# A change to a kernel

A Trainium2 kernel in Tile for eight cores. Each change is traced through the code before it is run; then its result is given, and at the end why.

## The inputs

From the reference program:

~~~python
D_MODEL = 1024
BATCH = 1
SEQ = 1024
DEPTH = 1
MEM_LEN = 256
MIX_WIDTH = D_MODEL
GDN_HEADS = 4
GDN_HEAD_DIM = 128
GDN_WIDTH = GDN_HEADS * GDN_HEAD_DIM
CFM_WIDTH = MIX_WIDTH - GDN_WIDTH
GDN_SHORT_CONV = 4
CHUNK = 64
CFM_KERNEL = 31
XATTN_HEADS = 4
XATTN_HEAD_DIM = D_MODEL // XATTN_HEADS
D_FF = 2816
FFN_CONV = 3
EPS = 1e-6
IN_COLS = 4 * GDN_WIDTH + 2 * GDN_HEADS + 2 * CFM_WIDTH
kernel_name = "hybrid_gdn_conformer_xattn_convffn"
_drawn_inputs = setup_float32
def setup_float32(seed: int = 0) -> dict:
    key = jax.random.key(0)
    ks = jax.random.split(key, 24)
    f32 = jnp.float32
    def nrm(k, shape, scale):
        return jax.random.normal(k, shape, f32) * scale
    x = nrm(ks[0], (BATCH, SEQ, D_MODEL), 1.0)
    mem = nrm(ks[1], (BATCH, MEM_LEN, D_MODEL), 1.0)
    norm_g = 1.0 + nrm(ks[2], (DEPTH, 6, D_MODEL), 0.05)
    w_in = nrm(ks[3], (DEPTH, D_MODEL, IN_COLS), D_MODEL ** -0.5)
    gdn_conv_w = nrm(ks[4], (DEPTH, GDN_SHORT_CONV, 3 * GDN_WIDTH), GDN_SHORT_CONV ** -0.5)
    gdn_a_log = jnp.log(jax.random.uniform(ks[5], (DEPTH, GDN_HEADS), f32, 1.0, 16.0))
    dt = jnp.exp(jax.random.uniform(ks[6], (DEPTH, GDN_HEADS), f32,
                                    math.log(1e-3), math.log(1e-1)))
    gdn_dt_bias = dt + jnp.log(-jnp.expm1(-dt))
    gdn_norm_g = 1.0 + nrm(ks[7], (DEPTH, GDN_HEAD_DIM), 0.05)
    cfm_dw_w = nrm(ks[8], (DEPTH, CFM_KERNEL, CFM_WIDTH), CFM_KERNEL ** -0.5)
    cfm_dw_b = nrm(ks[9], (DEPTH, CFM_WIDTH), 0.02)
    cfm_ln_g = 1.0 + nrm(ks[10], (DEPTH, CFM_WIDTH), 0.05)
    cfm_ln_b = nrm(ks[11], (DEPTH, CFM_WIDTH), 0.02)
    w_out = nrm(ks[12], (DEPTH, MIX_WIDTH, D_MODEL), MIX_WIDTH ** -0.5)
    mem_norm_g = 1.0 + nrm(ks[13], (DEPTH, D_MODEL), 0.05)
    xa_w_q = nrm(ks[14], (DEPTH, D_MODEL, D_MODEL), D_MODEL ** -0.5)
    xa_w_kv = nrm(ks[15], (DEPTH, D_MODEL, 2 * D_MODEL), D_MODEL ** -0.5)
    xa_w_o = nrm(ks[16], (DEPTH, D_MODEL, D_MODEL), D_MODEL ** -0.5)
    ffn_w_up = nrm(ks[17], (DEPTH, D_MODEL, 2 * D_FF), D_MODEL ** -0.5)
    ffn_conv_w = nrm(ks[18], (DEPTH, FFN_CONV, 2 * D_FF), FFN_CONV ** -0.5)
    ffn_conv_b = nrm(ks[19], (DEPTH, 2 * D_FF), 0.02)
    ffn_w_down = nrm(ks[20], (DEPTH, D_FF, D_MODEL), D_FF ** -0.5)
    return {"x": x, "mem": mem, "norm_g": norm_g, "w_in": w_in, "gdn_conv_w": gdn_conv_w,
            "gdn_a_log": gdn_a_log, "gdn_dt_bias": gdn_dt_bias, "gdn_norm_g": gdn_norm_g,
            "cfm_dw_w": cfm_dw_w, "cfm_dw_b": cfm_dw_b, "cfm_ln_g": cfm_ln_g, "cfm_ln_b": cfm_ln_b,
            "w_out": w_out, "mem_norm_g": mem_norm_g, "xa_w_q": xa_w_q, "xa_w_kv": xa_w_kv,
            "xa_w_o": xa_w_o, "ffn_w_up": ffn_w_up, "ffn_conv_w": ffn_conv_w,
            "ffn_conv_b": ffn_conv_b, "ffn_w_down": ffn_w_down}
def setup_float32(seed=0):
    import zlib
    import numpy as np
    out = dict(_drawn_inputs(seed))
    spreads = {}
    factors = {'cfm_ln_b': 4.841, 'ffn_conv_b': 4.067}
    for name, (base, spread) in spreads.items():
        noise = np.random.default_rng([zlib.crc32(name.encode()), seed]).standard_normal(out[name].shape)
        drawn = base * np.exp(spread * noise) if base else spread * noise
        out[name] = __import__('jax').numpy.asarray(drawn.astype(out[name].dtype))
    for name, factor in factors.items():
        out[name] = (out[name] * factor).astype(out[name].dtype)
    return out
def setup_inputs():
    return {k: jnp.asarray(v).astype(jnp.bfloat16) for k, v in setup_float32(0).items()}
~~~

## The kernel

This version passes the check below. Parts that the changes do not touch are left out, as marked.

~~~python
import ml_dtypes
import numpy as np
import concourse.bass as bass
from concourse import mybir
from concourse.libnrt import PhysicalAddress, get_dma_mask_from_physical, logical_to_physical_core_id
AF = mybir.ActivationFunctionType
ALU = mybir.AluOpType
AX = mybir.AxisListType
BF = mybir.dt.bfloat16
F32 = mybir.dt.float32
G8 = [list(range(8))]
EPS = 1e-6
NEG = -30000.0
def input_shard_spec():
    return {}
def _const_bf():
    i = np.arange(128)
    blocks = [np.eye(128)]
    blocks.append(np.where(i[None, :] >= i[:, None], 0.0, NEG))
    for lv in range(7):
        s = 1 << lv
        same = (i[:, None] // (2 * s)) == (i[None, :] // (2 * s))
        lower = ((i[None, :] // s) % 2 == 1) & ((i[:, None] // s) % 2 == 0)
        m = (same & lower).astype(np.float64)
        blocks.append(-m if lv == 0 else m)
    return np.concatenate(blocks, axis=1).astype(ml_dtypes.bfloat16)
def _const_f32():
    i = np.arange(128)
    return np.concatenate([np.eye(128), (i[:, None] <= i[None, :]) * 1.0], axis=1).astype(np.float32)
def _const_core():
    t = np.zeros((8, 128, 2), np.float32)
    for c in range(8):
        t[c, :, 0] = 1.0 if c >= 4 else 0.0
        t[c, :, 1] = 1.0 if c >= 1 else 0.0
    return t
def kernel(tc, ins, outs):
# ... lines 37 to 49 left out
    V, S, P, T = nc.vector, nc.scalar, nc.gpsimd, nc.tensor
    D = nc.sync.dma_start
    DA = nc.scalar.dma_start
    import contextlib
    es = contextlib.ExitStack()
    with es:
        cst = es.enter_context(tc.sbuf_pool(name="cst", bufs=1))
        mid = es.enter_context(tc.sbuf_pool(name="mid", bufs=1))
        wp = es.enter_context(tc.sbuf_pool(name="wp", bufs=1))
# ... lines 59 to 63 left out
        def mkps(pool, tag):
            def f(dt=F32):
                n = (512 if dt == F32 else 1024)
                return pool.tile([128, n], dt, name="ps" + tag, tag=tag)
            return f
        psP, psC, psN, psS, psF = mkps(pP, "P"), mkps(pC, "C"), mkps(pN, "N"), mkps(pS, "S"), mkps(pF, "F")
        s_send = mid.tile([128, 128], BF, name="s_send")
        s_recv = mid.tile([128, 8, 128], BF, name="s_recv")
        o_send = mid.tile([128, 8, 128], BF, name="o_send")
        o_recv = mid.tile([128, 8, 128], BF, name="o_recv")
        kv_send = mid.tile([128, 512], BF, name="kv_send")
        kv_all = mid.tile([128, 8, 512], BF, name="kv_all")
        hl_send = mid.tile([128, 16], BF, name="hl_send")
        hl_recv = mid.tile([128, 8, 16], BF, name="hl_recv")
# ... lines 78 to 84 left out
        cb = cst.tile([128, 9 * 128], BF, name="cb")
        cf = cst.tile([128, 256], F32, name="cf")
        cm = cst.tile([128, 2], F32, name="cm")
# ... lines 88 to 93 left out
        dgc2 = wp.tile([128, 2, 31, 128], BF, name="dgc2", tag="C")
        w_q = wp.tile([128, 8, 1024], BF, name="w_q", tag="B")
        w_out = wp.tile([128, 8, 1024], BF, name="w_out", tag="A")
        epool = tc.sbuf_pool(name="early", bufs=1)
        ep = epool.__enter__()
        w_cfm = ep.tile([128, 8, 1024], BF, name="w_cfm")
        w_a = ep.tile([128, 8, 512], BF, name="w_a")
        w_ab = ep.tile([128, 8, 8], BF, name="w_ab")
        xt = [ep.tile([128, 1024], BF, name=f"xt{n}", tag="xt", bufs=4) for n in range(4)]
        xh = ep.tile([32, 1024], BF, name="xh")
        rows1 = ep.tile([124, 128], BF, name="rows1")
        rows2 = ep.tile([12, 128], BF, name="rows2")
        rowsg = ep.tile([8, 128], BF, name="rowsg")
        rows2b = ep.tile([37, 128], BF, name="rows2b")
        rows3 = ep.tile([88, 128], BF, name="rows3")
        rows4 = ep.tile([88, 128], BF, name="rows4")
        memt = [ep.tile([128, 1024], BF, name=f"memt{m}", tag="xt", bufs=4) for m in range(2)]
        w_kv = ep.tile([128, 8, 256], BF, name="w_kv")
        dt_b = ep.tile([128, 8], BF, name="dt_b")
        wa_v = w_in[:, :, 0:2048].rearrange("p k (b c) -> p k b c", b=4)
        wa_t = w_a[:].rearrange("p k (b c) -> p k b c", b=4)
        def load_wa(k0, k1, b0, b1):
            for b in range(b0, b1):
                D(out=wa_t[:, k0:k1, b, :], in_=wa_v[:, k0:k1, b, bass.ds(hd_s * 128, 128)])
        warm = cst.tile([128, 1], F32, name="warm")
# ... lines 119 to 121 left out
        D(out=xt[0][:], in_=x[bass.ds(hf_s * 512, 128), :])
        D(out=cm[:], in_=cmd[bass.ds(pid_s, 1)].rearrange("a p f -> (a p) f"))
        D(out=xh[:], in_=x[bass.ds(hf_s * 480, 32), :])
# ... lines 125 to 134 left out
        D(out=dt_b[:, 0:4], in_=ins["gdn_a_log"][0:1, :].to_broadcast([128, 4]))
        D(out=dt_b[:, 4:8], in_=ins["gdn_dt_bias"][0:1, :].to_broadcast([128, 4]))
        D(out=cf[:], in_=cfd[:, :])
        D(out=cb[:, 128:], in_=cbd[:, 128:])
        D(out=rows1[:], in_=ins["cfm_dw_w"][0].rearrange("t (b p) -> (t b) p", p=128))
        for kk in range(4):
            D(out=w_cfm[:, 2 * kk:2 * kk + 2, :], in_=w_in[:, 2 * kk:2 * kk + 2, 2056:3080])
        load_wa(0, 8, 3, 4)
        D(out=rows2b[0:4, :], in_=ins["cfm_dw_b"][0].rearrange("(a p) -> a p", p=128))
        D(out=rows2b[4:8, :], in_=ins["cfm_ln_g"][0].rearrange("(a p) -> a p", p=128))
        D(out=rows2b[8:12, :], in_=ins["cfm_ln_b"][0].rearrange("(a p) -> a p", p=128))
        D(out=rows2b[12:20, :], in_=ng[2].rearrange("(a p) -> a p", p=128))
        D(out=rows2b[20:28, :], in_=ng[4].rearrange("(a p) -> a p", p=128))
        D(out=rows2b[28:36, :], in_=ins["mem_norm_g"][0].rearrange("(a p) -> a p", p=128))
        D(out=rows2b[36:37, :], in_=ins["gdn_norm_g"][0:1, :])
# ... lines 150 to 152 left out
        D(out=w_kv[:, :, 0:128], in_=wkv[:, :, bass.ds(pid_s * 128, 128)])
        D(out=w_kv[:, :, 128:256], in_=wkv[:, :, bass.ds(pid_s * 128 + 1024, 128)])
        xres = mid.tile([128, 1024], BF, name="xres", tag="xres")
        g1b = mid.tile([128, 1024], BF, name="g1b")
        g3b = mid.tile([128, 1024], BF, name="g3b")
        g5b = mid.tile([128, 1024], BF, name="g5b")
# ... lines 159 to 161 left out
        wxo_v = ins["xa_w_o"][0].rearrange("(k p) c -> p k c", p=128)
        for kk in (2, 3, 0, 1):
            D(out=w_out[:, 2 * kk:2 * kk + 2, :], in_=wo_v[:, 2 * kk:2 * kk + 2, :])
        D(out=xres[:], in_=x[bass.ds(pid_s * 128, 128), :])
        D(out=g1b[:], in_=ng[1:2, :].to_broadcast([128, 1024]))
        for kk in range(4):
            D(out=w_q[:, 2 * kk:2 * kk + 2, :], in_=wq_v[:, 2 * kk:2 * kk + 2, :])
        D(out=g3b[:], in_=ng[3:4, :].to_broadcast([128, 1024]))
        D(out=g5b[:], in_=ng[5:6, :].to_broadcast([128, 1024]))
        D(out=rows3[:], in_=fcw[0:88, :])
        D(out=rows4[0:44, :], in_=fcw[88:132, :])
        D(out=rows4[44:88, :], in_=ins["ffn_conv_b"][0].rearrange("(a p) -> a p", p=128))
        ones_b = cst.tile([128, 128], BF, name="ones_b")
        P.memset(ones_b[:], 1.0)
        ones_f = cst.tile([128, 128], F32, name="ones_f")
        P.memset(ones_f[:], 1.0)
        mhalf = cst.tile([128, 8], F32, name="mhalf")
        P.memset(mhalf[:], -0.5)
        P.memset(o_send[:], 0.0)
        cnt = [0]
        last_pow = [None]
        def rstd(ss, n, inv, pool, parts=128, eps=EPS):
            cnt[0] += 1
            t = pool.tile([128, n], F32, name=f"rs{cnt[0]}")
            V.tensor_scalar(t[:parts], ss, inv, eps, ALU.mult, ALU.add)
            r = pool.tile([128, n], F32, name=f"rr{cnt[0]}")
            last_pow[0] = P.tensor_tensor(r[:parts], t[:parts], mhalf[:parts, 0:n], ALU.pow)
            return r
        def prstd(ss, pool, parts=128):
            cnt[0] += 1
            r = pool.tile([128, 1], F32, name=f"rp{cnt[0]}")
            V.tensor_scalar_add(r[:parts], ss, EPS)
            r2 = pool.tile([128, 1], F32, name=f"rq{cnt[0]}")
            P.tensor_tensor(r2[:parts], r[:parts], mhalf[:parts, 0:1], ALU.pow)
            return r2
        def to_cols(rows, nrow, name, pool, psn):
            p = psn(BF)
            n = nrow
            T.transpose(p[:, 0:nrow], rows[0:nrow, :], cb[0:nrow, 0:nrow])
            t = pool.tile([128, n], F32, name=name)
            V.tensor_copy(t[:], p[:, 0:nrow])
            return t
        def keep_warm(after, n):
            p = psN()
            with tc.issue_after(after.ins):
                for _ in range(n):
                    T.matmul(p[:], ident, cb[:, 0:512], start=True, stop=True)
        g0 = cst.tile([128, 8], F32, name="g0")
        xT = ep.tile([128, 8, 544], BF, name="xT")
        junk = ep.tile([128, 1024], BF, name="junk")
        ssx = ep.tile([128, 8], F32, name="ssx")
        def diag(dst, col, n, w):
            src_ = col if n is None else col[:, :, None].to_broadcast([128, n, w])
            pat = [[-1, w]] if n is None else [[0, n], [-1, w]]
            return P.affine_select(dst, src_, pattern=pat, compare_op=ALU.is_equal, fill=0.0, base=0, channel_multiplier=1)
        def norm_T(src, parts, col, dst_lo, mask=None, dve_sq=False):
# ... lines 218 to 224 left out
            dr = ep.tile([128, 128], BF, name="drx", tag="drx", bufs=2)
# ... lines 226 to 247 left out
        dgq = ep.tile([128, 12, 128], BF, name="dgq")
        diag(dgq[:], pr2, 12, 128)
        zT = ep.tile([128, 3, 516], BF, name="zT")
        qkvT = ep.tile([128, 3, 4, 128], BF, name="qkvT")
# ... lines 252 to 257 left out
        dwwb = ep.tile([128, 31, 4], BF, name="dwwb")
# ... lines 259 to 264 left out
        zab = ep.tile([128, 4, 8], F32, name="zab")
        V.tensor_copy(zab[:], pabv)
        zz = ep.tile([128, 2, 4], F32, name="zz")
# ... lines 268 to 270 left out
        sc = ep.tile([128, 2, 4], F32, name="sc")
        V.scalar_tensor_tensor(sc[:], zz[:], -1.0, zz[:], ALU.mult, ALU.min)
        ee = ep.tile([128, 2, 4], F32, name="ee")
        S.activation(ee[:], sc[:], AF.Exp)
        na = ep.tile([128, 4], F32, name="na")
        S.activation(na[:], dt_b[:, 0:4], AF.Exp)
        ll = ep.tile([128, 2, 4], F32, name="ll")
        S.activation(ll[:], ee[:], AF.Ln, bias=ones_f[:, 0:1])
        gneg = ep.tile([128, 4], F32, name="gneg")
        lnb = ep.tile([128, 4], F32, name="lnb")
# ... lines 281 to 286 left out
        gcl = ep.tile([128, 2, 4], F32, name="gcl")
        V.tensor_copy(gcl[:], pgc[:, 0:8].rearrange("p (a n) -> p a n", a=2))
        vx = ep.tile([128, 5, 4], F32, name="vx")
        ngc = ep.tile([128, 4], F32, name="ngc")
# ... lines 291 to 296 left out
        fx = ep.tile([128, 5, 4], F32, name="fx")
        S.activation(fx[:], vx[:], AF.Exp)
        def expmat(rowv, name):
            dg = ep.tile([128, 4, 128], F32, name="dg" + name, tag="dg", bufs=1)
            diag(dg[:], rowv, 4, 128)
            pe = psS()
            pev = pe[:].rearrange("p (n t) -> p n t", n=4)
            T.matmul(pe[:], ident, cb[:, None, 128:256].to_broadcast([128, 4, 128]), start=True, stop=False)
            T.matmul(pe[:], ones_f[:], dg[:].rearrange("p n t -> p (n t)"), start=False, stop=True)
            e = ep.tile([128, 4, 128], BF, name="e" + name)
            for n in range(4):
                S.activation(e[:, n, :], pev[:, n, :], AF.Exp, bias=ngc[:, n:n + 1])
            return e
        e1 = expmat(vx[:, 0], "1")
        def evac(i, dst, srcv):
            (S.copy if i % 2 == 0 else V.tensor_copy)(dst, srcv)
        def proj(n):
            c0 = 32 + 128 * n
            p = psP()
            pv = p[:, 0:384].rearrange("p (b t) -> p b t", b=3)
            for b in (1, 0, 2):
                for k in range(8):
                    T.matmul(pv[:, b, :], w_a[:, k, b * 128:(b + 1) * 128], xT[:, k, c0:c0 + 128], start=(k == 0), stop=(k == 7))
            evac(0, zT[:, :, 3 + 128 * n:131 + 128 * n], pv)
        def conv(n):
# ... lines 322 to 326 left out
            th = ep.tile([128, 3, 128], BF, name="thq", tag="thq", bufs=2)
# ... lines 328 to 330 left out
            sq = ep.tile([128, 2, 128], BF, name="sq", tag="sq", bufs=2)
# ... lines 332 to 336 left out
            dr = ep.tile([128, 2, 128], BF, name="dr", tag="dr", bufs=2)
# ... lines 338 to 341 left out
        for m in range(2):
            S.activation(junk[:], memt[m][:], AF.Square, scale=1.0 / 32, accum_out=ssx[:, 4 + m:5 + m])
            r = prstd(ssx[:, 4 + m:5 + m], ep)
            dr = ep.tile([128, 128], BF, name=f"drm{m}")
# ... lines 346 to 353 left out
        KV = ep.tile([128, 4, 256], BF, name="KV")
        kd = ep.tile([128, 4, 128], BF, name="kd")
        qf = ep.tile([128, 4, 128], BF, name="qf")
        AT = ep.tile([128, 4, 128], BF, name="AT")
        wu = ep.tile([128, 4, 256], BF, name="wu")
        def msk(lv):
            return cb[:, None, 256 + lv * 128:384 + lv * 128].to_broadcast([128, 2, 128])
        idb2 = cb[:, None, 0:128].to_broadcast([128, 2, 128])
        BT = [[None] * 7, [None] * 7]
        Nm, Mm = [None, None], [None, None]
        def v2(p):
            return p[:, 0:256].rearrange("p (n t) -> p n t", n=2)
        def l_part(hh):
# ... lines 367 to 370 left out
            LT = ep.tile([128, 2, 128], BF, name=f"LT{hh}")
            V.tensor_tensor(LT[:], v2(pk), e1[:, sl, :], ALU.mult)
            nm = ep.tile([128, 2, 128], BF, name="Nm", tag=f"Nm{hh}", bufs=2)
            V.tensor_tensor(nm[:], LT[:], msk(0), ALU.mult)
            V.tensor_tensor(nm[:], nm[:], idb2, ALU.add)
            for lv in range(1, 7):
                BT[hh][lv] = ep.tile([128, 2, 128], BF, name=f"BT{hh}{lv}", tag=f"BT{hh}", bufs=5)
                V.tensor_tensor(BT[hh][lv][:], LT[:], msk(lv), ALU.mult)
            pm = (psP, psC)[hh](BF)
            mm = ep.tile([128, 2, 128], BF, name="Mm", tag=f"Mm{hh}", bufs=2)
# ... lines 381 to 385 left out
        for b in range(4):
            dgb = ep.tile([128, 31, 128], BF, name=f"dgc{b}") if b < 2 else dgc2[:, b - 2]
# ... lines 388 to 395 left out
        dwb, lng, lnbi = pr[:, 0:4], pr[:, 4:8], pr[:, 8:12]
        g2, g4, gm, gng = pr[:, 12:20], pr[:, 20:28], pr[:, 28:36], pr[:, 36:37]
        V.tensor_scalar_mul(pr[:, 4:12], pr[:, 4:12], 0.5)
        V.tensor_scalar_mul(pr[:, 36:37], pr[:, 36:37], 0.5)
        for lv in range(1, 7):
            last = lv == 6
            X = [None, None]
            for hh in range(2):
                px = (psP, psC)[hh]()
                for n in range(2):
                    T.matmul(px[:, n * 128:(n + 1) * 128], BT[hh][lv][:, n, :], Mm[hh][:, n, :], start=True, stop=True)
                X[hh] = ep.tile([128, 2, 128], BF, name="X", tag=f"X{hh}", bufs=2)
                S.mul(X[hh][:], v2(px), -1.0)
            for hh in range(2):
                pn = (psP, psC)[hh]()
                if not last:
                    for n in range(2):
                        T.matmul(pn[:, 256 + n * 128:384 + n * 128], Nm[hh][:, n, :], X[hh][:, n, :], start=True, stop=False)
                        T.matmul(pn[:, 256 + n * 128:384 + n * 128], ident, Mm[hh][:, n, :], start=False, stop=True)
                for n in range(2):
                    T.matmul(pn[:, n * 128:(n + 1) * 128], X[hh][:, n, :], Nm[hh][:, n, :], start=True, stop=True)
                N2 = ep.tile([128, 2, 128], BF, name="Nm", tag=f"Nm{hh}", bufs=2)
                if not last:
                    M2 = ep.tile([128, 2, 128], BF, name="Mm", tag=f"Mm{hh}", bufs=2)
                    mv = pn[:, 256:512].rearrange("p (n t) -> p n t", n=2)
                    evac(hh, M2[:], mv)
                    Mm[hh] = M2
                V.tensor_tensor(N2[:], Nm[hh][:], v2(pn), ALU.add)
                Nm[hh] = N2
        def fb(i):
            return fx[:, i, :, None].to_broadcast([128, 4, 128])
        def tok(src):
            p = psN(BF)
            for n in range(4):
                T.transpose(p[:, n * 128:(n + 1) * 128], src[:, n, :], ident)
            return p[:, 0:512].rearrange("p (n t) -> p n t", n=4)
        pkt = tok(kT)
        V.tensor_tensor(KV[:, :, 0:128], pkt, fb(0), ALU.mult)
# ... lines 434 to 436 left out
        for hh in range(2):
            pq = psN()
            for n in range(2):
                T.matmul(pq[:, n * 128:(n + 1) * 128], kT[:, 2 * hh + n, :], qT[:, 2 * hh + n, :], start=True, stop=True)
            V.tensor_tensor(AT[:, 2 * hh:2 * hh + 2, :], v2(pq), e2[:, 2 * hh:2 * hh + 2, :], ALU.mult)
        PT = ep.tile([128, 4, 128], BF, name="PT")
        for hh in range(2):
            pw = (psP, psC)[hh]()
            pwv = pw[:].rearrange("p (n t) -> p n t", n=2)
            for n in range(2):
                T.matmul(pwv[:, n, :], Nm[hh][:, n, :], KV[:, 2 * hh + n, :], start=True, stop=True)
            S.mul(wu[:, 2 * hh:2 * hh + 2, 0:128], pwv[:, :, 0:128], -1.0)
            V.tensor_copy(wu[:, 2 * hh:2 * hh + 2, 128:256], pwv[:, :, 128:256])
            pp = psN()
            ppv = v2(pp)
            for n in range(2 * hh, 2 * hh + 2):
                T.matmul(ppv[:, n - 2 * hh, :], wu[:, n, 0:128], kd[:, n, :], start=True, stop=True)
                V.scalar_tensor_tensor(PT[:, n, :], ident, fx[:, 3, n:n + 1], ppv[:, n - 2 * hh, :], ALU.mult, ALU.add)
        SG = [None] * 5
        for n in range(4):
            pc = psS()
            chain_i = T.matmul(pc[:, 0:128], kd[:, n, :], wu[:, n, 128:256], start=True, stop=(n == 0))
            if n > 0:
                chain_i = T.matmul(pc[:, 0:128], PT[:, n, :], SG[n][:, 0:128], start=False, stop=True)
            if n < 3:
                SG[n + 1] = ep.tile([128, 256], BF, name=f"SG{n + 1}")
                V.tensor_copy(SG[n + 1][:, 0:128], pc[:, 0:128])
                T.matmul(pc[:, 128:256], PT[:, n, :], SG[n][:, 128:256] if n > 0 else ident, start=True, stop=True)
                S.copy(SG[n + 1][:, 128:256], pc[:, 128:256])
            else:
                V.tensor_copy(s_send[:], pc[:, 0:128])
        inc = cc.remote_dma_broadcast_einops(s_recv[:], s_send[:], remote_sem=sem_s, repeat="R p f -> S p R f")
        cc.wait_inc(sem_s, inc, acquire=[s_recv[:]], expected_ns=2000)
        pqt = psP()
        pqtv = pqt[:].rearrange("p (n t) -> p n t", n=4)
        for n in range(4):
            T.matmul(pqtv[:, n, :], qf[:, n, :], ident, start=True, stop=False)
            T.matmul(pqtv[:, n, :], wu[:, n, 0:128], AT[:, n, :], start=False, stop=True)
        QT = ep.tile([128, 4, 128], BF, name="QT")
        S.copy(QT[:], pqtv)
        pqg = psP()
        pqgv = pqg[:].rearrange("p (n t) -> p n t", n=4)
        for n in range(1, 4):
            T.matmul(pqgv[:, n, :], SG[n][:, 128:256], QT[:, n, :], start=True, stop=True)
        QG = ep.tile([128, 4, 128], BF, name="QG")
        S.copy(QG[:, 1:4, :], pqgv[:, 1:4, :])
        zg = ep.tile([128, 4, 128], BF, name="zg")
        for n in range(4):
            pgt = psF()
            for k in range(8):
                T.matmul(pgt[:, 0:128], xT[:, k, 32 + 128 * n:160 + 128 * n], w_a[:, k, 384:512], start=(k == 0), stop=(k == 7))
            tg = ep.tile([128, 128], BF, name="tg", tag="tg", bufs=4)
            S.activation(tg[:], pgt[:, 0:128], AF.Tanh, scale=0.5)
            zr = ep.tile([128, 128], BF, name="zr", tag="zr", bufs=4)
            S.copy(zr[:], pgt[:, 0:128])
            V.scalar_tensor_tensor(zg[:, n, :], tg[:], 1.0, zr[:], ALU.add, ALU.mult)
        xl = ep.tile([128, 8, 160], BF, name="xl", tag="dgq")
        V.tensor_copy(xl[:], xT[:, :, bass.ds(hd_v * 128, 160)])
        cg = ep.tile([128, 4, 160], BF, name="cg")
        for b in range(4):
            pa = psF()
            for half in (1, 0):
                col = half * 512 + b * 128
                for k in range(8):
                    T.matmul(pa[:, half * 160:half * 160 + 160], w_cfm[:, k, col:col + 128], xl[:, k, :], start=(k == 0), stop=(k == 7))
            th = ep.tile([128, 160], BF, name="th", tag="th", bufs=2)
            S.activation(th[:], pa[:, 160:320], AF.Tanh, scale=0.5)
            ca = ep.tile([128, 160], BF, name="ca", tag="ca", bufs=2)
            S.copy(ca[:], pa[:, 0:160])
            V.scalar_tensor_tensor(cg[:, b, :], th[:], 1.0, ca[:], ALU.add, ALU.mult)
        cv = ep.tile([128, 4, 128], BF, name="cv", tag="e1")
        for b in range(4):
            pcv = psF()
            for t in range(31):
                T.matmul(pcv[:, 0:128], dgc[b][:, t, :], cg[:, b, 2 + t:130 + t], start=(t == 0), stop=(t == 30))
            S.activation(cv[:, b, :], pcv[:, 0:128], AF.Identity, bias=dwb[:, b:b + 1])
        mT = ep.tile([128, 8, 256], BF, name="mT", tag="zT")
        for m in range(2):
            for hv in range(2):
                p = psF()
                pv = p[:].rearrange("p (k t) -> p k t", k=4)
                for k in range(4):
                    T.matmul(pv[:, k, :], memt[m][:, (4 * hv + k) * 128:(4 * hv + k + 1) * 128], drm[m][:], start=True, stop=True)
                for k in range(4):
                    S.activation(mT[:, 4 * hv + k, m * 128:(m + 1) * 128], pv[:, k, :], AF.Copy, scale=gm[:, 4 * hv + k:4 * hv + k + 1])
        s_in = ep.tile([128, 128], BF, name="s_in")
        s_in_i = V.tensor_scalar_mul(s_in[:], s_recv[:, bass.ds(hd_v, 1), :].rearrange("p o f -> p (o f)"), cm[:, 0:1])
        s_in_c = cst.tile([128, 1], BF, name="s_in_c")
        V.tensor_copy(s_in_c[:], s_in[:, 0:1])
        po = psP()
        pov = po[:].rearrange("p (n t) -> p n t", n=4)
        for n in range(4):
            T.matmul(pov[:, n, :], AT[:, n, :], wu[:, n, 128:256], start=True, stop=False)
            if n > 0:
                T.matmul(pov[:, n, :], QT[:, n, :], SG[n][:, 0:128], start=False, stop=False)
            po_i = T.matmul(pov[:, n, :], (QT if n == 0 else QG)[:, n, :], s_in[:], start=False, stop=True)
        sso = ep.tile([128, 4], F32, name="sso")
        og = ep.tile([128, 4, 128], BF, name="og")
        jko = ep.tile([128, 128], BF, name="jko")
        for n in range(4):
            jko_i = S.activation(jko[:], pov[:, n, :], AF.Square, accum_out=sso[:, n:n + 1])
        og_i = V.tensor_tensor(og[:], pov, zg[:], ALU.mult)
        ro = rstd(sso[:], 4, 1.0 / 128, ep)
        V.tensor_tensor(o_send[:, bass.ds(hf_v * 4, 4), :], og[:], ro[:, :, None].to_broadcast([128, 4, 128]), ALU.mult)
        pkk = psP()
        with tc.issue_after(po_i.ins):
            for k in range(8):
                T.matmul(pkk[:, 0:256], w_kv[:, k, 0:128], mT[:, k, :], start=(k == 0), stop=(k == 7))
            for m in range(2):
                for k in range(8):
                    T.matmul(pkk[:, 256 + m * 128:384 + m * 128], mT[:, k, m * 128:(m + 1) * 128], w_kv[:, k, 128:256], start=(k == 0), stop=(k == 7))
        with tc.issue_after(jko_i.ins):
            S.copy(kv_send[:], pkk[:])
        inc = cc.remote_dma_broadcast_einops(o_recv[:], o_send[:], remote_sem=sem_o, rearrange="R p S f -> S p R f")
        cc.wait_inc(sem_o, inc, acquire=[o_recv[:]], expected_ns=2000)
        inc = cc.remote_dma_broadcast_einops(kv_all[:], kv_send[:], remote_sem=sem_kv, repeat="R p f -> S p R f")
        cc.wait_inc(sem_kv, inc, acquire=[kv_all[:]])
        with tc.issue_after(s_in_i.ins):
            pmu = psF()
            for b in range(4):
                T.matmul(pmu[:, 0:128], ones_b[:], cv[:, b, :], start=(b == 0), stop=(b == 3))
            xc = ep.tile([128, 4, 128], F32, name="xc", tag="dg", bufs=1)
            V.scalar_tensor_tensor(xc[:], pmu[:, None, 0:128].to_broadcast([128, 4, 128]), -1.0 / 512, cv[:], ALU.mult, ALU.add)
            xs = ep.tile([128, 4, 128], BF, name="xs", tag="e2")
            with tc.issue_after(jko_i.ins):
                S.activation(xs[:], xc[:], AF.Square)
            pvr = psF()
            for b in range(4):
                T.matmul(pvr[:, 128:129], xs[:, b, :], ones_b[:, 0:1], start=(b == 0), stop=(b == 3))
            with tc.issue_after(og_i.ins):
                rl = rstd(pvr[:, 128:129], 1, 1.0 / 512, ep)
                dl = ep.tile([128, 128], F32, name="dl")
                V.tensor_scalar_mul(dl[:], identf, rl[:, 0:1])
                T.matmul(pvr[:, 0:128], ones_f[:], dl[:], start=True, stop=True)
                V.tensor_tensor(xc[:], xc[:], pvr[:, None, 0:128].to_broadcast([128, 4, 128]), ALU.mult)
                cT = mid.tile([128, 4, 128], BF, name="cT")
                vc = ep.tile([128, 4, 128], BF, name="vc")
                tcf = ep.tile([128, 4, 128], BF, name="tcf")
                for b in range(4):
                    V.tensor_scalar(vc[:, b, :], xc[:, b, :], lng[:, b:b + 1], lnbi[:, b:b + 1], ALU.mult, ALU.add)
                for b in range(4):
                    S.activation(tcf[:, b, :], xc[:, b, :], AF.Tanh, scale=lng[:, b:b + 1], bias=lnbi[:, b:b + 1])
                V.scalar_tensor_tensor(cT[:], tcf[:], 1.0, vc[:], ALU.add, ALU.mult)
        y = [psC(), psC()]
        for j in range(2):
            for b in range(4):
                T.matmul(y[j][:], cT[:, b, :], w_out[:, 4 + b, j * 512:(j + 1) * 512], start=(b == 0), stop=False)
        por = psN(BF)
        porv = por[:, 0:512].rearrange("p (n t) -> p n t", n=4)
        orv = ep.tile([128, 4, 128], BF, name="orv")
# ... lines 587 to 589 left out
        oT = mid.tile([128, 4, 128], BF, name="oT")
        V.tensor_scalar_mul(oT[:], porv, gng[:, 0:1])
        for j in range(2):
            for b in range(4):
                y_i = T.matmul(y[j][:], oT[:, b, :], w_out[:, b, j * 512:(j + 1) * 512], start=False, stop=(b == 3))
        keep_warm(y_i, 14)
        w_o = wp.tile([128, 8, 1024], BF, name="w_o", tag="C")
        for kk in range(4):
            P.tensor_copy(w_o[:, 2 * kk, 0:1], kv_all[:, 0, 0:1])
        for kk in range(4):
            D(out=w_o[:, 2 * kk:2 * kk + 2, :], in_=wxo_v[:, 2 * kk:2 * kk + 2, :])
        f3 = to_cols(rows3, 88, "f3", cst, psS)
        f4 = to_cols(rows4, 88, "f4", cst, psS)
        epool.__exit__(None, None, None)
        lpool = es.enter_context(tc.sbuf_pool(name="late", bufs=1, reuse_waits="tile"))
        wup_v = ins["ffn_w_up"][0].rearrange("(k p) c -> p k c", p=128)
        wdn_v = ins["ffn_w_down"][0].rearrange("(k p) c -> p k c", p=128)
        w_up_t, w_down_t = [None] * 8, [None] * 9
        for i in range(9):
            if i < 2:
                w_up_t[i] = lpool.tile([128, 8, 2, 256], BF, name=f"wu{i}")
        for i in range(9):
            if 2 <= i < 8:
                if i == 2:
                    w_down_t[0] = lpool.tile([128, 2, 1024], BF, name="wd0")
                    w_down_t[1] = lpool.tile([128, 2, 1024], BF, name="wd1")
                w_up_t[i] = lpool.tile([128, 8, 2, 256], BF, name=f"wu{i}")
        for i in range(2, 9):
            w_down_t[i] = lpool.tile([128, 2, 1024], BF, name=f"wd{i}")
        mp = es.enter_context(tc.sbuf_pool(name="mp", bufs=1))
        def load_up(i):
            for j in range(2):
                D(out=w_up_t[i][:, :, j, :], in_=wup_v[:, :, j * 2816 + i * 256:j * 2816 + (i + 1) * 256])
        def load_down(i):
            D(out=w_down_t[i][:] if i < 9 else w_down_t[i], in_=wdn_v[:, 2 * i:2 * i + 2, :])
        def load_ffn(i):
            load_up(i)
            load_down(i)
        def gate(i, src_):
            for sl in (w_up_t[i][:, 0, 0, 0:1], w_up_t[i][:, 0, 1, 0:1], w_down_t[i][:, 0, 0:1]):
                P.tensor_copy(sl, src_)
        for i in range(2):
            load_up(i)
        for i in range(2):
            P.tensor_copy(w_down_t[i][:, 0, 0:1], s_in_c[:, 0:1])
            load_down(i)
        for i in range(2, 7):
            gate(i, kv_all[:, 0, 0:1])
            load_ffn(i)
        jk2 = mid.tile([128, 512], BF, name="jk2")
        def gain_part(yb, gb):
            cnt[0] += 1
            c0 = mp.tile([128, 2], F32, name=f"c0{cnt[0]}")
            yg = []
            for j in range(2):
                t = mp.tile([128, 512], F32, name="pt", tag="pt", bufs=2)
                S.activation(jk2[:], yb[j][:], AF.Square, scale=1.0 / 32, accum_out=c0[:, j:j + 1])
                V.tensor_tensor(t[:], yb[j][:], gb[:, j * 512:(j + 1) * 512], ALU.mult)
                yg.append(t)
            return yg, rsum(c0, f"r{cnt[0]}")
        def rsum(c, name):
            t = mp.tile([128, 1], F32, name="ct" + name)
            V.tensor_scalar(t[:], c[:, 0:1], c[:, 1:2], EPS, ALU.add, ALU.add)
            r = mp.tile([128, 1], F32, name="cr" + name)
            P.tensor_tensor(r[:], t[:], mhalf[:, 0:1], ALU.pow)
            return r
        def resid(yb, gb, hin, gcol, hout, dstT, scaled):
            yg, r = gain_part(yb, gb)
            c1 = mp.tile([128, 2], F32, name=f"c1{cnt[0]}")
            for j in range(2):
                sl = slice(j * 512, (j + 1) * 512)
                V.scalar_tensor_tensor(hout[:, sl], yg[j][:], r[:, 0:1], hin[:, sl], ALU.mult, ALU.add)
                if scaled:
                    S.activation(jk2[:], hout[:, sl], AF.Square, scale=1.0 / 32, accum_out=c1[:, j:j + 1])
            d2 = ident
            if scaled:
                r2 = rsum(c1, f"s{cnt[0]}")
                dd = mp.tile([128, 128], BF, name=f"d2{cnt[0]}")
                diag(dd[:], r2[:, 0:1].to_broadcast([128, 128]), None, 128)
                d2 = dd[:]
            for k0, k1, psn in ((0, 4, psF), (4, 6, psF), (6, 8, psN)):
                p = psn()
                pv = p[:].rearrange("p (k t) -> p k t", k=4)
                for k in range(k0, k1):
                    T.matmul(pv[:, k - k0, :], hout[:, k * 128:(k + 1) * 128], d2, start=True, stop=True)
                if k0 == 4:
                    for k in range(k0, k1):
                        S.activation(dstT[:, k, :], pv[:, k - k0, :], AF.Copy, scale=gcol[:, k:k + 1])
                else:
                    V.tensor_tensor(dstT[:, k0:k1, :], pv[:, 0:k1 - k0, :], gcol[:, k0:k1, None].to_broadcast([128, k1 - k0, 128]), ALU.mult)
            if not scaled:
                for j in range(2):
                    S.activation(jk2[:], hout[:, j * 512:(j + 1) * 512], AF.Square, scale=1.0 / 32, accum_out=c1[:, j:j + 1])
                r2 = rsum(c1, f"s{cnt[0]}")
            return r2
        hT = mp.tile([128, 8, 128], BF, name="hT")
        h1 = mp.tile([128, 1024], BF, name="h1", tag="h1", bufs=1)
        h2 = mid.tile([128, 1024], BF, name="h2", tag="xres")
        rh = resid(y, g1b, xres, g2, h1, hT[:], False)
        rq = mp.tile([128, 1], F32, name="rq")
        V.tensor_scalar_mul(rq[:], rh[:], 1.0 / 16)
        qhT = mp.tile([128, 8, 128], BF, name="qhT")
        oaT = mp.tile([128, 8, 128], BF, name="oaT")
        mx = mp.tile([128, 4], F32, name="mx")
        sm = mp.tile([128, 4], F32, name="sm")
        y = [psC(), psC()]
        mn = mp.tile([128, 4], F32, name="mn")
        ph = []
        for h in range(4):
            p = psP()
            pv = p[:, 0:256].rearrange("p (c t) -> p c t", c=2)
            for c in range(2):
                for k in range(8):
                    T.matmul(pv[:, c, :], w_q[:, k, (2 * h + c) * 128:(2 * h + c + 1) * 128], hT[:, k, :], start=(k == 0), stop=(k == 7))
            evac(h, qhT[:, 2 * h:2 * h + 2, :], pv)
            psc = psF()
            for c in range(2):
                T.matmul(psc[:, 0:256], qhT[:, 2 * h + c, :], kv_all[:, 2 * h + c, 0:256], start=(c == 0), stop=(c == 1))
            V.reduce_max(mx[:, h:h + 1], psc[:, 0:256], AX.X)
            V.tensor_scalar(mn[:, h:h + 1], mx[:, h:h + 1], rq[:, 0:1], -1.0, ALU.mult, ALU.mult)
            pe_ = mp.tile([128, 256], BF, name=f"pe{h}")
            S.activation(pe_[:], psc[:, 0:256], AF.Exp, bias=mn[:, h:h + 1], scale=rq[:, 0:1], accum_out=sm[:, h:h + 1])
            V.reciprocal(sm[:, h:h + 1], sm[:, h:h + 1])
            pn_ = mp.tile([128, 256], BF, name=f"pn{h}")
            V.tensor_scalar_mul(pn_[:], pe_[:], sm[:, h:h + 1])
            ph.append(pn_)
        for h in range(4):
            pt = (psN, psS)[h % 2](BF)
            for m in range(2):
                T.transpose(pt[:, m * 128:(m + 1) * 128], ph[h][:, m * 128:(m + 1) * 128], ident)
            pT = mp.tile([128, 2, 128], BF, name=f"pT{h}")
            evac(h + 1, pT[:], pt[:, 0:256].rearrange("p (m t) -> p m t", m=2))
            pov2 = psP()
            for c in range(2):
                for m in range(2):
                    T.matmul(pov2[:, c * 128:(c + 1) * 128],
                             kv_all[:, 2 * h + c, 256 + m * 128:384 + m * 128], pT[:, m, :], start=(m == 0), stop=(m == 1))
            evac(h, oaT[:, 2 * h:2 * h + 2, :], pov2[:, 0:256].rearrange("p (c t) -> p c t", c=2))
        for h in range(4):
            for j in range(2):
                for k in (2 * h, 2 * h + 1):
                    y_i = T.matmul(y[j][:], oaT[:, k, :], w_o[:, k, j * 512:(j + 1) * 512], start=(k == 0), stop=(k == 7))
        keep_warm(y_i, 14)
        wA = wp.tile([128, 8, 2, 512], BF, name="wA", tag="A")
        wB = wp.tile([128, 8192], BF, name="wB", tag="B")
# ... lines 735 to 738 left out
        fT = mp.tile([128, 8, 130], BF, name="fT")
        resid(y, g3b, h1, g4, h2, fT[:, :, 2:130], True)
        V.tensor_copy(hl_send[:].rearrange("p (k t) -> p k t", t=2), fT[:, :, 128:130])
        def up(pv, i, lo, hi):
            wt = w_up_t[i // 2]
            cs = (i % 2) * 128
            for j in range(2):
                for k in range(8):
                    m_ = T.matmul(pv[:, j, lo:hi], wt[:, k, j, cs:cs + 128], fT[:, k, lo:hi], start=(k == 0), stop=(k == 7))
            return m_
        def up_ps(i):
            p = (psP, psF, psS, psP, psF)[i % 5]()
            return p[:, 0:260].rearrange("p (j t) -> p j t", j=2)
        early = []
        for i in range(2):
            pv = up_ps(i)
            up(pv, i, 2, 130)
            early.append(pv)
        inc = cc.remote_dma_broadcast_einops(hl_recv[:], hl_send[:], remote_sem=sem_hl, repeat="R p f -> S p R f")
        cc.wait_inc(sem_hl, inc, acquire=[hl_recv[:]], expected_ns=2000)
        V.tensor_scalar_mul(fT[:, :, 0:2], hl_recv[:, bass.ds(prev_v, 1), :].rearrange("p o (k t) -> p (o k) t", t=2), cm[:, 1:2])
        for i in range(7, 11):
            gate(i, fT[:, 0, 0:1])
            load_ffn(i)
        cctx.__exit__(None, None, None)
        fin = wp.tile([128, 8, 1024], BF, name="fin", tag="C")
        zer = nc.inline_tensor(np.zeros((1, 8192), ml_dtypes.bfloat16), name="zer")
        D(out=fin[:].rearrange("p a b -> p (a b)"), in_=zer[:, :].to_broadcast([128, 8192]))
        c2ctx = tc.collective(replica_groups=G8, shared_outs=[fin[:]], sems=2)
        c2 = c2ctx.__enter__()
        yf = [psC(), psC()]
        def fcol(t, blk):
            idx = t * 44 + blk
            return f3[:, idx:idx + 1] if idx < 88 else f4[:, idx - 88:idx - 87]
        for i in range(22):
            if i < 2:
                pv = early[i]
                up(pv, i, 0, 2)
            else:
                pv = up_ps(i)
                up(pv, i, 0, 130)
            u = []
            for j in range(2):
                blk = i + 22 * j
                t0 = mp.tile([128, 128], F32, name=f"t0{j}", tag=f"t0{j}", bufs=3)
                S.activation(t0[:], pv[:, j, 2:130], AF.Identity, scale=fcol(2, blk), bias=f4[:, 44 + blk:45 + blk])
                V.scalar_tensor_tensor(t0[:], pv[:, j, 1:129], fcol(1, blk), t0[:], ALU.mult, ALU.add)
                V.scalar_tensor_tensor(t0[:], pv[:, j, 0:128], fcol(0, blk), t0[:], ALU.mult, ALU.add)
                u.append(t0)
            sa = mp.tile([128, 128], F32, name="sa", tag="sa", bufs=2)
            S.activation(sa[:], u[0][:], AF.Silu)
            gt = mp.tile([128, 128], BF, name="gt", tag="gt", bufs=4)
# ... lines 791 to 793 left out
        ob = mp.tile([128, 1024], BF, name="ob", tag="h1", bufs=1)
        yg, r5 = gain_part(yf, g5b)
        for j in range(2):
            sl = slice(j * 512, (j + 1) * 512)
            V.scalar_tensor_tensor(ob[:, sl], yg[j][:], r5[:, 0:1], h2[:, sl], ALU.mult, ALU.add)
        for arm in tc.SwitchCoreId([mybir.EngineType.Pool]):
            r = arm.logical % 8
# ... lines 801 to 814 left out
        for j in range(2):
            sl = slice(j * 512, (j + 1) * 512)
            D(out=out.rearrange("(r p) c -> p r c", p=128)[:, :, sl], in_=fin[:, :, sl])
        c2ctx.__exit__(None, None, None)
~~~

## The check

Each version is built for the chip and then run in the instruction-level simulator with its race detector on. The run must end, and the outputs must be finite and agree with the reference within bounds. A version can fail by a data race, a semaphore race, a deadlock, NaN or inf, wrong values, a read of memory that it has not written, or a refusal by the build. The simulator fills memory that was never written with NaN and refuses most reads of bytes that still belong to an earlier tile. Tile gives a tile its slot at its first write; tiles of one tag take their slots in the order in which the code first writes them, while other ready work may be reordered; a deadlock over slots is found when the kernel is built.

## Change 1, to the kernel above

~~~diff
--- before.py
+++ after.py
@@ -513,38 +513,49 @@
         mT = ep.tile([128, 8, 256], BF, name="mT", tag="zT")
         for m in range(2):
             for hv in range(2):
-                p = psF()
+                p = psC()
                 pv = p[:].rearrange("p (k t) -> p k t", k=4)
                 for k in range(4):
                     T.matmul(pv[:, k, :], memt[m][:, (4 * hv + k) * 128:(4 * hv + k + 1) * 128], drm[m][:], start=True, stop=True)
-                for k in range(4):
-                    S.activation(mT[:, 4 * hv + k, m * 128:(m + 1) * 128], pv[:, k, :], AF.Copy, scale=gm[:, 4 * hv + k:4 * hv + k + 1])
+                evac(hv, mT[:, 4 * hv:4 * hv + 4, m * 128:(m + 1) * 128], pv)
+        for k in range(8):
+            P.tensor_scalar(w_kv[:, k, :], w_kv[:, k, :], gm[:, k:k + 1], None, ALU.mult)
         s_in = ep.tile([128, 128], BF, name="s_in")
         s_in_i = V.tensor_scalar_mul(s_in[:], s_recv[:, bass.ds(hd_v, 1), :].rearrange("p o f -> p (o f)"), cm[:, 0:1])
         s_in_c = cst.tile([128, 1], BF, name="s_in_c")
         V.tensor_copy(s_in_c[:], s_in[:, 0:1])
-        po = psP()
-        pov = po[:].rearrange("p (n t) -> p n t", n=4)
+        po = [psP(), psP()]
         for n in range(4):
-            T.matmul(pov[:, n, :], AT[:, n, :], wu[:, n, 128:256], start=True, stop=False)
+            pon = po[n // 2][:, (n % 2) * 128:(n % 2 + 1) * 128]
+            T.matmul(pon, AT[:, n, :], wu[:, n, 128:256], start=True, stop=False)
             if n > 0:
-                T.matmul(pov[:, n, :], QT[:, n, :], SG[n][:, 0:128], start=False, stop=False)
-            po_i = T.matmul(pov[:, n, :], (QT if n == 0 else QG)[:, n, :], s_in[:], start=False, stop=True)
+                T.matmul(pon, QT[:, n, :], SG[n][:, 0:128], start=False, stop=False)
+            po_i = T.matmul(pon, (QT if n == 0 else QG)[:, n, :], s_in[:], start=False, stop=True)
         sso = ep.tile([128, 4], F32, name="sso")
         og = ep.tile([128, 4, 128], BF, name="og")
         jko = ep.tile([128, 128], BF, name="jko")
-        for n in range(4):
-            jko_i = S.activation(jko[:], pov[:, n, :], AF.Square, accum_out=sso[:, n:n + 1])
-        og_i = V.tensor_tensor(og[:], pov, zg[:], ALU.mult)
+        for hh in (0, 1):
+            for n in (2 * hh, 2 * hh + 1):
+                jko_i = S.activation(jko[:], po[hh][:, (n % 2) * 128:(n % 2 + 1) * 128], AF.Square, accum_out=sso[:, n:n + 1])
+            og_i = V.tensor_tensor(og[:, 2 * hh:2 * hh + 2, :], v2(po[hh]), zg[:, 2 * hh:2 * hh + 2, :], ALU.mult)
         ro = rstd(sso[:], 4, 1.0 / 128, ep)
         V.tensor_tensor(o_send[:, bass.ds(hf_v * 4, 4), :], og[:], ro[:, :, None].to_broadcast([128, 4, 128]), ALU.mult)
+        f3 = cst.tile([128, 88], F32, name="f3")
+        f4 = cst.tile([128, 88], F32, name="f4")
+        for t_, rw in ((f3, rows3), (f4, rows4)):
+            p = psS(BF)
+            with tc.issue_after(po_i.ins):
+                T.transpose(p[:, 0:88], rw[0:88, :], cb[0:88, 0:88])
+            with tc.issue_after(og_i.ins):
+                V.tensor_copy(t_[:], p[:, 0:88])
         pkk = psP()
         with tc.issue_after(po_i.ins):
             for k in range(8):
                 T.matmul(pkk[:, 0:256], w_kv[:, k, 0:128], mT[:, k, :], start=(k == 0), stop=(k == 7))
             for m in range(2):
                 for k in range(8):
-                    T.matmul(pkk[:, 256 + m * 128:384 + m * 128], mT[:, k, m * 128:(m + 1) * 128], w_kv[:, k, 128:256], start=(k == 0), stop=(k == 7))
+                    kv_i = T.matmul(pkk[:, 256 + m * 128:384 + m * 128], mT[:, k, m * 128:(m + 1) * 128], w_kv[:, k, 128:256], start=(k == 0), stop=(k == 7))
+        keep_warm(kv_i, 12)
         with tc.issue_after(jko_i.ins):
             S.copy(kv_send[:], pkk[:])
         inc = cc.remote_dma_broadcast_einops(o_recv[:], o_send[:], remote_sem=sem_o, rearrange="R p S f -> S p R f")
@@ -565,18 +576,20 @@
                 T.matmul(pvr[:, 128:129], xs[:, b, :], ones_b[:, 0:1], start=(b == 0), stop=(b == 3))
             with tc.issue_after(og_i.ins):
                 rl = rstd(pvr[:, 128:129], 1, 1.0 / 512, ep)
+                ln_pow = last_pow[0]
                 dl = ep.tile([128, 128], F32, name="dl")
                 V.tensor_scalar_mul(dl[:], identf, rl[:, 0:1])
                 T.matmul(pvr[:, 0:128], ones_f[:], dl[:], start=True, stop=True)
-                V.tensor_tensor(xc[:], xc[:], pvr[:, None, 0:128].to_broadcast([128, 4, 128]), ALU.mult)
                 cT = mid.tile([128, 4, 128], BF, name="cT")
                 vc = ep.tile([128, 4, 128], BF, name="vc")
                 tcf = ep.tile([128, 4, 128], BF, name="tcf")
                 for b in range(4):
+                    V.tensor_tensor(xc[:, b, :], xc[:, b, :], pvr[:, 0:128], ALU.mult)
+                for b in range(4):
+                    S.activation(tcf[:, b, :], xc[:, b, :], AF.Tanh, scale=lng[:, b:b + 1], bias=lnbi[:, b:b + 1])
                     V.tensor_scalar(vc[:, b, :], xc[:, b, :], lng[:, b:b + 1], lnbi[:, b:b + 1], ALU.mult, ALU.add)
                 for b in range(4):
-                    S.activation(tcf[:, b, :], xc[:, b, :], AF.Tanh, scale=lng[:, b:b + 1], bias=lnbi[:, b:b + 1])
-                V.scalar_tensor_tensor(cT[:], tcf[:], 1.0, vc[:], ALU.add, ALU.mult)
+                    V.scalar_tensor_tensor(cT[:, b, :], tcf[:, b, :], 1.0, vc[:, b, :], ALU.add, ALU.mult)
         y = [psC(), psC()]
         for j in range(2):
             for b in range(4):
@@ -594,12 +607,6 @@
                 y_i = T.matmul(y[j][:], oT[:, b, :], w_out[:, b, j * 512:(j + 1) * 512], start=False, stop=(b == 3))
         keep_warm(y_i, 14)
         w_o = wp.tile([128, 8, 1024], BF, name="w_o", tag="C")
-        for kk in range(4):
-            P.tensor_copy(w_o[:, 2 * kk, 0:1], kv_all[:, 0, 0:1])
-        for kk in range(4):
-            D(out=w_o[:, 2 * kk:2 * kk + 2, :], in_=wxo_v[:, 2 * kk:2 * kk + 2, :])
-        f3 = to_cols(rows3, 88, "f3", cst, psS)
-        f4 = to_cols(rows4, 88, "f4", cst, psS)
         epool.__exit__(None, None, None)
         lpool = es.enter_context(tc.sbuf_pool(name="late", bufs=1, reuse_waits="tile"))
         wup_v = ins["ffn_w_up"][0].rearrange("(k p) c -> p k c", p=128)
@@ -633,9 +640,19 @@
         for i in range(2):
             P.tensor_copy(w_down_t[i][:, 0, 0:1], s_in_c[:, 0:1])
             load_down(i)
-        for i in range(2, 7):
-            gate(i, kv_all[:, 0, 0:1])
-            load_ffn(i)
+        with tc.issue_after(ln_pow.ins):
+            for kk in range(4):
+                P.tensor_copy(w_o[:, 2 * kk, 0:1], dl[:, 0:1])
+            for i in range(2, 7):
+                gate(i, dl[:, 0:1])
+        for kk in range(4):
+            D(out=w_o[:, 2 * kk:2 * kk + 2, :], in_=wxo_v[:, 2 * kk:2 * kk + 2, :])
+        for i in (2, 4):
+            load_up(i)
+            load_up(i + 1)
+            load_down(i)
+            load_down(i + 1)
+        load_ffn(6)
         jk2 = mid.tile([128, 512], BF, name="jk2")
         def gain_part(yb, gb):
             cnt[0] += 1
@@ -644,12 +661,16 @@
             for j in range(2):
                 t = mp.tile([128, 512], F32, name="pt", tag="pt", bufs=2)
                 S.activation(jk2[:], yb[j][:], AF.Square, scale=1.0 / 32, accum_out=c0[:, j:j + 1])
-                V.tensor_tensor(t[:], yb[j][:], gb[:, j * 512:(j + 1) * 512], ALU.mult)
+                if j == 1:
+                    r = rsum(c0, f"r{cnt[0]}")
+                with tc.issue_after(ct_i[0].ins) if j == 1 else contextlib.nullcontext():
+                    V.tensor_tensor(t[:], yb[j][:], gb[:, j * 512:(j + 1) * 512], ALU.mult)
                 yg.append(t)
-            return yg, rsum(c0, f"r{cnt[0]}")
+            return yg, r
+        ct_i = [None]
         def rsum(c, name):
             t = mp.tile([128, 1], F32, name="ct" + name)
-            V.tensor_scalar(t[:], c[:, 0:1], c[:, 1:2], EPS, ALU.add, ALU.add)
+            ct_i[0] = V.tensor_scalar(t[:], c[:, 0:1], c[:, 1:2], EPS, ALU.add, ALU.add)
             r = mp.tile([128, 1], F32, name="cr" + name)
             P.tensor_tensor(r[:], t[:], mhalf[:, 0:1], ALU.pow)
             return r
@@ -695,16 +716,19 @@
         y = [psC(), psC()]
         mn = mp.tile([128, 4], F32, name="mn")
         ph = []
-        for h in range(4):
+        q_i = [None] * 4
+        def q_proj(h):
             p = psP()
             pv = p[:, 0:256].rearrange("p (c t) -> p c t", c=2)
-            for c in range(2):
-                for k in range(8):
-                    T.matmul(pv[:, c, :], w_q[:, k, (2 * h + c) * 128:(2 * h + c + 1) * 128], hT[:, k, :], start=(k == 0), stop=(k == 7))
+            for k in range(8):
+                for c in range(2):
+                    q_i[h] = T.matmul(pv[:, c, :], w_q[:, k, (2 * h + c) * 128:(2 * h + c + 1) * 128], hT[:, k, :], start=(k == 0), stop=(k == 7))
             evac(h, qhT[:, 2 * h:2 * h + 2, :], pv)
+        def scores(h, after):
             psc = psF()
-            for c in range(2):
-                T.matmul(psc[:, 0:256], qhT[:, 2 * h + c, :], kv_all[:, 2 * h + c, 0:256], start=(c == 0), stop=(c == 1))
+            with tc.issue_after(after.ins):
+                for c in range(2):
+                    T.matmul(psc[:, 0:256], qhT[:, 2 * h + c, :], kv_all[:, 2 * h + c, 0:256], start=(c == 0), stop=(c == 1))
             V.reduce_max(mx[:, h:h + 1], psc[:, 0:256], AX.X)
             V.tensor_scalar(mn[:, h:h + 1], mx[:, h:h + 1], rq[:, 0:1], -1.0, ALU.mult, ALU.mult)
             pe_ = mp.tile([128, 256], BF, name=f"pe{h}")
@@ -713,6 +737,11 @@
             pn_ = mp.tile([128, 256], BF, name=f"pn{h}")
             V.tensor_scalar_mul(pn_[:], pe_[:], sm[:, h:h + 1])
             ph.append(pn_)
+        q_proj(0)
+        for h in range(1, 4):
+            q_proj(h)
+            scores(h - 1, q_i[h])
+        scores(3, q_i[3])
         for h in range(4):
             pt = (psN, psS)[h % 2](BF)
             for m in range(2):
~~~

### Trace

1. Hunks in order.
 - mT: PSUM from `psC()` instead of `psF()`; plain `evac` copies; `gm` is multiplied into `w_kv` on Pool.
 - `po`: one P tile becomes a list of two, 256 columns used in each; the Square and `og` reads are split per half.
 - `f3`, `f4`: transposes move up, through `psS(BF)`; tiles in `cst`; `keep_warm(kv_i, 12)` added on `psN`.
 - LayerNorm tail: per-block operations; `ln_pow` saved.
 - `w_o` touches and loads move after the late pool opens; the touches of `w_o` and `w_up_t[2..6]`, `w_down_t[2..6]` read `dl` instead of `kv_all`.
 - `gain_part`: `rsum` traced inside the loop, second product issued after `ct_i`.
 - q projection: split into `q_proj` and `scores`; the k and c loops are exchanged.

2. mT and gm. Originally feature d of the memory, on partition p of chunk k, was scaled by `gm[:, k]`. Both users of mT contract over exactly that partition against `w_kv[:, k, ...]`: K through `w_kv[:, k, 0:128]`, V through `w_kv[:, k, 128:256]`. Scaling all 256 columns of `w_kv[:, k, :]` gives the same product. Does an earlier halving touch gm? The halved columns are 4:12 and 36; gm is 28:36. The Pool operation has both operands in SBUF, so the PSUM ban does not apply. `w_kv` is DMA-written before, and the pkk matmuls that read it are traced afterwards, so the dependency is tracked. `evac` shape: `pv` is 128x4x128 and the destination slice is 4 by 128. The K and V products carry over.

3. The psC slots. Four tiles pass through tag C, each read by an evacuation, and all are traced before `y = [psC(), psC()]`. The last earlier users are the `pw` tiles, whose readers `S.mul` and `V.tensor_copy` need nothing later. No cycle arises here; the pool's `bufs` line is left out.

4. `po`. n=0: bank `po[0]`, columns 0:128, start, then `s_in` with stop. n=1: columns 128:256 of the same bank; its start clears bank bits, but group 0 is already complete and its data stays. n=2 and 3 do likewise in `po[1]`. The groups run one after another, so nothing still adds after a clear. Reads: hh=1 uses n=2,3 at columns 0 and 128 of `po[1]`; `v2` gives 256 columns. If P had few slots, the write to `po[1]` or `pkk` would wait for readers of `po[0]`, and those need only finished matmuls and `zg`. It closes.

5. f3 and f4. `rows3` and `rows4` are loaded in full, 88 rows, before this. Each transpose outputs 88 BF columns; 88 is even. The copies are ordered after `og_i`, which needs only `po` and `zg`. Should psS have one slot, the second transpose waits for the first copy, which waits for `og_i`, already fed by `po_i`. Then pkk proceeds. `fcol` reads `f3` and `f4` under the same names. `keep_warm` writes a psN tile nobody reads, with start on each matmul; `por` follows it in the tag. It closes.

6. LayerNorm tail. `xc[:, b, :]` times `pvr[:, 0:128]` takes one PSUM input. The Tanh and the `vc` line read the same block, and `cT[:, b, :]` combines them. Same arithmetic; `rl`'s column 128:129 of `pvr` is read before `dl`'s matmul starts, through the dependency. Fine.

7. `dl` as touch source. `dl` is an `ep` tile, and `epool.__exit__` runs before `P.tensor_copy(w_o[:, 2 * kk, 0:1], dl[:, 0:1])` and `gate(i, dl[:, 0:1])`. Can late tiles lie over `dl` while it is still to be read? The late pool has `reuse_waits="tile"`, and a release depends on all accessors of a tile. If a `w_up_t[i]` with i in 2..6 covered `dl`, its first write would be the touch that also reads `dl`. Late tiles take 8 x 8192 + 9 x 4096 = 102400 bytes; `dl` is allocated late in `ep`, but the sum of `ep` cannot be formed, as parts are left out. `s_in_c`, by contrast, was copied into `cst` before its use after the exit. This stays an open risk of a deadlock or a refused read; no printed line proves it.

8. Loads. The w_o DMAs write bytes touched on Pool, so each waits for its touch; the touches keep the tag C wait on `dgc2`. Loads 2..6 each go out once: pairs (2,3), (4,5), then 6; 7..10 stay later. The dropped `kv_all` wait only moved timing; attention's reads of `kv_all` still follow `cc.wait_inc(sem_kv, ...)`.

9. `gain_part`. At j=1 both columns of `c0` are written before `rsum` is traced; `ct_i` is then set. The second product waits for it on the Vector queue, and `ct_i` does not need that product. `ct_i = [None]` is bound before the first call. No cycle.

10. q projection, by hand. One tile `p`, columns 0:128 for c=0 and 128:256 for c=1: 256 fp32, inside one 2 KiB bank, all four quadrants.
 - k=0, c=0: `start=(k == 0)` clears the bank's bits, writes columns 0:128 with W0·h0, sets those bits.
 - k=0, c=1: start again. Does its clear reach columns 0:128? The Trainium skill says that `first_mm` clears the written bits of the whole bank for every quadrant the output touches, whichever bytes it writes. So the bits of columns 0:128 are cleared; 128:256 are written and set.
 - k=1, c=0: no start, bits clear, so it overwrites: the k=0 product is lost. Bits are set now.
 - k=1, c=1: bits set, accumulates properly.
 - k=4 and k=7: both groups add; the last carries stop.
 Columns 0:128 therefore hold the sum over k=1..7 only; 128:256 hold k=0..7. In the removed code c was outer, so c=0 had finished all eight before c=1 started. The skill names this very case: two groups open in one bank, with the first group's next matmul overwriting and no error raised.

11. Does it reach the output? For h=0..3, `qhT[:, 2h]` misses one eighth of its contraction, 128 of 1024 inputs. Scores use 256 dims, half of them damaged, so the score error variance is about 1/16 of the score's: roughly a quarter of its spread. With softmax over 256 memories at scores of order one, attention weights shift by tens of percent. The attention result goes through `w_o` and an RMS normalisation in `resid`, then into `h2` at unit scale, so the error is not scaled down. All values remain finite.

12. `scores`. It is issued after `q_i[h]`; `scores(h - 1)` reads `qhT` of the previous head, evacuated before. `ph` is appended in order 0..3. No slot cycle: the psF tile of head h-1 is read by Vector and Scalar work that does not wait on later PE work.

13. Weighing. The loop exchange of step 10 is certain on every schedule, on all cores, and gives finite wrong numbers that no guard reports. Step 7 could stop the run sooner, yet depends on placement not visible. The forecast is wrong values in the output, beginning at the query projection.

Verdict before the run: it gives wrong values (chance of passing: 4 in 100).

### Result

The version deadlocked.

~~~text
concourse.bass_interp.DeadlockException: Deadlock detected!
Tile fin_1935 (needed by I-1936, InstDMACopy from kernel.py::795) is waiting for a slot of tag 'C' of pool 'wp' (bufs=1); all of that tag's slots are held by w_o_1527.
If the tiles on a line above must be live at the same time, raise bufs= for their tag or give some of them another tag.
Core 0, ins I-1528, BassTilePoolBoundary (release boundary of pool early) from kernel.py::610 deadlocked waiting for instruction I-1564, InstTensorCopy from kernel.py::637 to complete in instruction I-1528
Core 0, ins I-1528, BassTilePoolBoundary (release boundary of pool early) from kernel.py::610 deadlocked waiting for instruction I-1568, InstTensorCopy from kernel.py::637 to complete in instruction I-1528
Core 0, ins I-1528, BassTilePoolBoundary (release bo
~~~

## Trying a fix

Step 7 left this open: I-1528, releasing pool early at line 610, waits for gate copies I-1564 and I-1568 (line 637), which read `dl` yet write late tiles. The touch source needs a home in `cst`. Step 10's flag fault lies behind it and is mended too. The message is cut.

~~~diff
--- before.py
+++ after.py
@@ -580,4 +580,6 @@
                 dl = ep.tile([128, 128], F32, name="dl")
                 V.tensor_scalar_mul(dl[:], identf, rl[:, 0:1])
+                dl_c = cst.tile([128, 1], F32, name="dl_c")
+                V.tensor_copy(dl_c[:], dl[:, 0:1])
                 T.matmul(pvr[:, 0:128], ones_f[:], dl[:], start=True, stop=True)
                 cT = mid.tile([128, 4, 128], BF, name="cT")
@@ -643,7 +645,7 @@
         with tc.issue_after(ln_pow.ins):
             for kk in range(4):
-                P.tensor_copy(w_o[:, 2 * kk, 0:1], dl[:, 0:1])
+                P.tensor_copy(w_o[:, 2 * kk, 0:1], dl_c[:, 0:1])
             for i in range(2, 7):
-                gate(i, dl[:, 0:1])
+                gate(i, dl_c[:, 0:1])
         for kk in range(4):
             D(out=w_o[:, 2 * kk:2 * kk + 2, :], in_=wxo_v[:, 2 * kk:2 * kk + 2, :])
@@ -723,5 +725,5 @@
             for k in range(8):
                 for c in range(2):
-                    q_i[h] = T.matmul(pv[:, c, :], w_q[:, k, (2 * h + c) * 128:(2 * h + c + 1) * 128], hT[:, k, :], start=(k == 0), stop=(k == 7))
+                    q_i[h] = T.matmul(pv[:, c, :], w_q[:, k, (2 * h + c) * 128:(2 * h + c + 1) * 128], hT[:, k, :], start=(k == 0 and c == 0), stop=(k == 7))
             evac(h, qhT[:, 2 * h:2 * h + 2, :], pv)
         def scores(h, after):
~~~

With `dl_c` in `cst`, no printed access to an early tile follows the exit, so the boundary can complete before the gates. It adds 4 bytes per partition of data. In `q_proj` one start clears the bank; the c=1 group then overwrites clear bits at k=0, and neither group loses a product. This needs c=0 to stay first on the TensorE queue; both share operands' readiness, so that is likely. Left-out slot counts remain the main risk. Chance of passing: 82 in 100.

The patched version stopped with an error in the simulator.

~~~text
concourse.bass_interp.WorkerFailure: Worker process crashed during simulation: 1 (exit code 1), 3 (exit code 1), 4 (exit code 1), 5 (exit code 1), 6 (exit code 1), 8 (exit code 1)
Worker 1 raised RuntimeError: I-1664: start=False matmul into psP_1648 outside an open accumulation group in that PSUM bank (none started, already stopped, or the data belongs to another group): missing start=True?
(The other workers' errors are in this exception's `raised`, and on stderr.)
~~~

### A second try, on top of the first

The deadlock is gone, so moving the touch source to `dl_c` cured it. The first patch's other half fell short. I-1664 writes `psP_1648` with start=False where the simulator sees no open accumulation group. In `q_proj` the line `start=(k == 0 and c == 0)` starts only columns 0:128. The next matmul, k=0 and c=1, writes columns 128:256, which belong to no started group. On clear bits it would overwrite, but the check requires a start for every group. Change 1's own flags do start both, yet the second start clears the first group's bits, as step 10 counted. With k outside c in one bank, neither choice serves. Each column group must finish its eight matmuls before the next starts. Restoring c outside k supplies that without another P slot, whose count is left out.

~~~diff
--- before.py
+++ after.py
@@ -723,7 +723,7 @@
             p = psP()
             pv = p[:, 0:256].rearrange("p (c t) -> p c t", c=2)
-            for k in range(8):
-                for c in range(2):
-                    q_i[h] = T.matmul(pv[:, c, :], w_q[:, k, (2 * h + c) * 128:(2 * h + c + 1) * 128], hT[:, k, :], start=(k == 0 and c == 0), stop=(k == 7))
+            for c in range(2):
+                for k in range(8):
+                    q_i[h] = T.matmul(pv[:, c, :], w_q[:, k, (2 * h + c) * 128:(2 * h + c + 1) * 128], hT[:, k, :], start=(k == 0), stop=(k == 7))
             evac(h, qhT[:, 2 * h:2 * h + 2, :], pv)
         def scores(h, after):
~~~

Both groups now start and stop in turn, as in the passing kernel, so each half keeps eight products. `q_i[h]` is still the head's last matmul, and the split into `q_proj` and `scores` stays. The run had already reached this point in the simulator, so the first try's build and slots hold. The later part, with the later calls of `gain_part`, has not yet been checked, and the output values remain a small risk. Chance of passing: 91 in 100.

The patched version passed the check.

The first try's run had already shown that moving the source to `dl_c` ends the deadlock; this run shows that the restored loop order ends the refusal. A chip run was not made. The patch cures both faults and gives up one part of the change, k outside c. The second try read I-1664 as k=0 and c=1, and the numbers speak against that. Tiles and instructions are numbered in one sequence: `w_o_1527` stands directly before I-1528, and `fin_1935` before I-1936. By that count the sixteen matmuls after `psP_1648` are I-1649 to I-1664. So I-1664 is the last one, k=7 and c=1, and k=0 and c=1 had been accepted as I-1650. The matmul just before I-1664, k=7 and c=0, carries `stop=(k == 7)`, which fits the message's "already stopped". So "the check requires a start for every group" is not what the run shows, and "neither choice serves" is too strong. Separate banks would keep k outside c, and one start with one stop, the stop on k=7 and c=1, may do so in one bank; neither was run. `dl_c` could equally live in `mid`.

## Why change 1 failed

A pool's release boundary waits for all accessors of its tiles, even those traced after the exit. The first message shows this for the `dl` copies, and it fits Tile's rule that a tile's release depends on all its accessors. That the copies in turn wait for space from that boundary is likely; the message breaks off before it. The passing kernel was protected because its touch sources were `kv_all` in `mid`, `s_in_c` in `cst` and `fT` in `mp`, none of them in `early`.

The second fault has its own rule. On the chip, the Trainium skill on PSUM says, a start clears the written bits of the whole bank in the quadrants written, so two groups open there cannot both start. One start for both is sound on a chip if its matmul comes first, since the other group finds clear bits. The simulator asks more: a matmul without start must come while a group is open in the bank, and by the count above the c=0 stop had closed it before the last c=1 matmul. On the chip the stop flag has no effect, so the first try's flags were refused by the check and not by the chip's rule. Eight matmuls of c=0 and then eight of c=1 satisfy both, as before the change.

The trace in hindsight. Step 7 found the right lines but left them as "an open risk", saying "no printed line proves it". It considered a late tile lying over `dl` and asked for a placement sum, where the boundary of the whole pool was what waited. The printed order was enough to see the danger: an `ep` tile, `epool.__exit__`, `lpool`, then a copy that reads the one and first writes the other. The contrast with `s_in_c`, which the step itself drew, pointed the same way.

Step 13 ranked step 10 first, although a deadlock over slots is found at the build, before any value exists. Step 8 called the dropped `kv_all` wait a matter of timing, but did not ask what the new source `dl` makes the boundary of `early` wait for.

Step 10's account of the bits rests on the skill. No run executed change 1's own flags, so neither its lost product nor step 11's estimate was tested. The first try replaced those flags with a single start but kept a stop for each c, and the simulator refused that. Step 13's claim that no guard reports the fault is also doubtful: the message shows that the simulator checks accumulation groups, so it would probably have stopped at change 1's flags instead of giving wrong values. The patched version has c outside k again.

To carry over. When a change gives a later instruction a new source tile, check that the tile's pool is still open there; if the reader also first-writes a tile of a pool opened after that exit, copy the source into a longer-lived pool before the exit. When a change exchanges loops around matmuls, check that no start falls in a bank and quadrant where another group still has matmuls to add. If groups on disjoint columns must interleave there, only the first matmul issued may start, and for the simulator no stop should come before the last matmul.
